# A change to a kernel

A Trainium2 kernel in raw Bass. Each change is traced through the code before it is run; then its result is given, and at the end why.

## The inputs

From the reference program:

~~~python
D_MODEL = 1024
BATCH = 1
SEQ = 1024
DEPTH = 2
EPS = 1e-5
ATTN_HEADS = 8
ATTN_KV_HEADS = 2
HEAD_DIM = 64
WINDOW = 128
ATTN_BLOCK = 128
ATTN_WIDTH = ATTN_HEADS * HEAD_DIM
KV_WIDTH = ATTN_KV_HEADS * HEAD_DIM
POOL_WINDOWS = (2, 4, 8, 16)
POOL_GROUPS = 4
POOL_WIDTH = D_MODEL // 2
POOL_GROUP_DIM = POOL_WIDTH // POOL_GROUPS
AP_IN = ATTN_WIDTH + 2 * KV_WIDTH + POOL_WIDTH
AP_OUT = ATTN_WIDTH + POOL_WIDTH
SSD_INNER = 2 * D_MODEL
SSD_HEAD_DIM = 64
SSD_HEADS = SSD_INNER // SSD_HEAD_DIM
SSD_GROUPS = 4
SSD_STATE = 128
SSD_CONV = 4
SSD_CHUNK = 128
SSD_CONV_DIM = SSD_INNER + 2 * SSD_GROUPS * SSD_STATE
SSD_IN = 2 * SSD_INNER + 2 * SSD_GROUPS * SSD_STATE + SSD_HEADS
FFN_HIDDEN = -(-8 * D_MODEL // (3 * 256)) * 256
N_EVEN = (DEPTH + 1) // 2
N_ODD = DEPTH // 2
kernel_name = "hybrid_swa_sink_pool_ssd_trunk"
_drawn_inputs = setup_inputs
def setup_inputs(seed: int = 0) -> dict:
    key = jax.random.key(seed)
    ks = jax.random.split(key, 24)
    f32 = jnp.float32
    def nrm(k, shape, scale):
        return jax.random.normal(k, shape, f32) * scale
    x = jax.random.normal(ks[0], (BATCH, SEQ, D_MODEL), f32)
    mix_norm_w = 1.0 + nrm(ks[1], (DEPTH, D_MODEL), 0.1)
    ap_w_in = nrm(ks[2], (N_EVEN, D_MODEL, AP_IN), D_MODEL ** -0.5)
    ap_sinks = nrm(ks[3], (N_EVEN, ATTN_HEADS), 0.5)
    pool_w = nrm(ks[4], (N_EVEN, POOL_GROUPS, POOL_GROUP_DIM, POOL_GROUP_DIM), POOL_GROUP_DIM ** -0.5)
    pool_scale = 1.0 + nrm(ks[5], (N_EVEN, POOL_WIDTH), 0.1)
    ap_w_out = nrm(ks[6], (N_EVEN, AP_OUT, D_MODEL), AP_OUT ** -0.5)
    ssd_w_in = nrm(ks[7], (N_ODD, D_MODEL, SSD_IN), D_MODEL ** -0.5)
    ssd_conv_w = nrm(ks[8], (N_ODD, SSD_CONV, SSD_CONV_DIM), SSD_CONV ** -0.5)
    ssd_conv_b = nrm(ks[9], (N_ODD, SSD_CONV_DIM), 0.02)
    dt0 = jnp.exp(jax.random.uniform(ks[10], (N_ODD, SSD_HEADS), f32, math.log(1e-3), math.log(1e-1)))
    ssd_dt_bias = dt0 + jnp.log(-jnp.expm1(-dt0))
    ssd_A_log = jnp.log(jax.random.uniform(ks[11], (N_ODD, SSD_HEADS), f32, 1.0, 16.0))
    ssd_D = 1.0 + nrm(ks[12], (N_ODD, SSD_HEADS), 0.1)
    ssd_norm_w = 1.0 + nrm(ks[13], (N_ODD, SSD_INNER), 0.1)
    ssd_w_out = nrm(ks[14], (N_ODD, SSD_INNER, D_MODEL), SSD_INNER ** -0.5)
    ffn_norm_w = 1.0 + nrm(ks[15], (DEPTH, D_MODEL), 0.1)
    w_gate = nrm(ks[16], (DEPTH, D_MODEL, FFN_HIDDEN), D_MODEL ** -0.5)
    w_up = nrm(ks[17], (DEPTH, D_MODEL, FFN_HIDDEN), D_MODEL ** -0.5)
    w_down = nrm(ks[18], (DEPTH, FFN_HIDDEN, D_MODEL), FFN_HIDDEN ** -0.5)
    final_norm_w = 1.0 + nrm(ks[19], (D_MODEL,), 0.1)
    return {"x": x, "mix_norm_w": mix_norm_w, "ap_w_in": ap_w_in, "ap_sinks": ap_sinks,
            "pool_w": pool_w, "pool_scale": pool_scale, "ap_w_out": ap_w_out,
            "ssd_w_in": ssd_w_in, "ssd_conv_w": ssd_conv_w, "ssd_conv_b": ssd_conv_b,
            "ssd_dt_bias": ssd_dt_bias, "ssd_A_log": ssd_A_log, "ssd_D": ssd_D,
            "ssd_norm_w": ssd_norm_w, "ssd_w_out": ssd_w_out, "ffn_norm_w": ffn_norm_w,
            "w_gate": w_gate, "w_up": w_up, "w_down": w_down, "final_norm_w": final_norm_w}
def setup_inputs(seed=0):
    import zlib
    import numpy as np
    out = dict(_drawn_inputs(seed))
    spreads = {}
    factors = {'ap_sinks': 8.0, 'ssd_conv_b': 2.99}
    for name, (base, spread) in spreads.items():
        noise = np.random.default_rng([zlib.crc32(name.encode()), seed]).standard_normal(out[name].shape)
        drawn = base * np.exp(spread * noise) if base else spread * noise
        out[name] = __import__('jax').numpy.asarray(drawn.astype(out[name].dtype))
    for name, factor in factors.items():
        out[name] = (out[name] * factor).astype(out[name].dtype)
    return out
~~~

## The kernel

This version passes the check below. Parts that the changes do not touch are left out, as marked.

~~~python
from contextlib import ExitStack
import concourse.bass as bass
from concourse import mybir
F32 = mybir.dt.float32
F32R = mybir.dt.float32r
ALU = mybir.AluOpType
ACT = mybir.ActivationFunctionType
AX_X = mybir.AxisListType.X
P = 128
EPS = 1e-5
NEG = -1e30
WINDOWS = (2, 4, 8, 16)
# ... lines 13 to 17 left out
BANK = 512
# ... lines 19 to 22 left out
    def count(self, name, more=0):
        v = self.n[name] + more
        return v if self.i is None or not self.per.get(name) else self.i * self.per[name] + v
# ... lines 26 to 35 left out
class Order:
    def __init__(self, names):
        self.at = {name: i + 1 for i, name in enumerate(names)}
        assert len(self.at) == len(names)
        self.total, self.seen = len(names), 0
    def count(self, layer, *name):
        return layer * self.total + self.at[name]
# ... lines 43 to 49 stand in the diff
          ssd_conv_b, ssd_dt_bias, ssd_A_log, ssd_D, ssd_norm_w, ssd_w_out, ffn_norm_w, w_gate, w_up,
          w_down, final_norm_w, out):
    S, DM = x.shape[1], x.shape[2]
    NT = S // P
    NK = DM // P
# ... lines 55 to 59 left out
    NP = NF // FB
# ... lines 61 to 63 left out
    G = 4
    HG = SH // G
    BG = INNER // P // G
    CONV = ssd_conv_w.shape[1]
# ... lines 68 to 83 left out
    with ExitStack() as ctx:
# ... lines 85 to 88 left out
        xres = sb("xres", [P, NT, DM])
# ... lines 90 to 120 left out
        ps = ctx.enter_context(nc.psum_tensor("ps", [P, 8, BANK], F32))
# ... lines 122 to 125 left out
        def f(ap):
            return ap.bitcast(F32)
# ... lines 128 to 176 left out
        comb_hi = at("comb_hi", 0, [H2, S], F32R)
        comb_val, comb_lo = at("comb_val", 8 * S, [H2, S]), at("comb_lo", 8 * S, [H2, S], F32R)
        t4_hi = at("t4_hi", 4 * S, [H2, BANK], F32R)
        t4_val, t4_lo = at("t4_val", 6 * S, [H2, BANK]), at("t4_lo", 6 * S, [H2, BANK], F32R)
# ... lines 181 to 188 left out
        h_set = work[:, 7 * BANK:14 * BANK]
# ... lines 190 to 205 left out
        parked_x = nc.dram_tensor("parked_x", (NT, P, DM), F32, kind="Internal").ap()
        hidden = nc.dram_tensor("hidden", (NP, P, 7 * BANK), F32, kind="Internal").ap()
# ... lines 208 to 246 left out
        class Piece:
            def __init__(self, n, i=None, per=0, turns=1):
# ... lines 249 to 252 left out
                def back(m, which):
# ... lines 254 to 258 left out
                def parts(m):
# ... lines 260 to 262 left out
            def count(self, more=0):
                return self.n + more if self.i is None else self.i * self.per + (self.n + more)
# ... lines 265 to 270 left out
        hi_order = Order([(0, n) for n in ("M1g", "M2g", "M5g", "M1u", "M2u", "M3g", "M6g", "M7g", "M4g", "M5u",
                                           "M6u", "M3u", "M7u")]
                         + [(1, "M1g"), (0, "M4u")] + [(1, n) for n in ("M2g", "M5g", "M6g", "M3g", "M7g")]
                         + [(p + s, n) for p in range(1, NP)
                            for s, n in ((0, "M1u"), (0, "M4g"), (0, "M2u"), (0, "M5u"), (0, "M6u"), (0, "M3u"),
                                         (0, "M7u"), (1, "M1g"), (0, "M4u"), (1, "M2g"), (1, "M5g"), (1, "M6g"),
                                         (1, "M3g"), (1, "M7g")) if p + s < NP])
        lo_order = Order([(0, n) for n in ("M1g", "M2g", "M5g", "M1u", "M2u", "M3g", "M6g", "M7g", "M4g",
                                           "M5u", "M6u", "M3u", "M7u")]
                         + [(1, "M1g"), (0, "M4u")] + [(1, n) for n in ("M2g", "M5g", "M6g", "M3g", "M7g")]
                         + [(p + s, n) for p in range(1, NP)
                            for s, n in ((0, "M1u"), (0, "M4g"), (0, "M2u"), (0, "M5u"), (0, "M6u"), (0, "M3u"),
                                         (0, "M7u"), (1, "M1g"), (0, "M4u"), (1, "M2g"), (1, "M5g"), (1, "M6g"),
                                         (1, "M3g"), (1, "M7g")) if p + s < NP])
        sum_order = Order([(p, m, n) for p in range(NP) for m in "gu" for n in (5, 6, 3, 7)])
        copy_order = Order([(0, n) for n in ("M1g", "M1u", "M5g", "M6g", "M5u", "M6u")]
                           + [(p, n) for p in range(1, NP) for n in ("M1g", "M5g", "M6g", "M1u", "M5u", "M6u")])
        c_order = Order([(0, n) for n in ("11g", "11u", "half12g", "12g", "22g", "12u", "22u")]
                        + [(p, n) for p in range(1, NP) for n in ("11g", "12g", "22g", "11u", "12u", "22u")])
        silu_order = Order([(p, n) for p in range(NP) for n in ("11", "12", "22", "21")])
        h_order = Order([(p, n) for p in range(NP) for n in ("11", "12", "22", "21", "S1", "S2", "S4", "S3")])
        comb_val_order = Order([(n, i) for i in range(4) for n in ("T1", "T2", "T3", "T4")])
        comb_hi_order = Order([("B11", 0), ("B21", 0), ("B11", 1), ("B21", 1), ("B11", 2), ("B21", 2), ("B12", 0), ("B22", 0),
                               ("T1", 0), ("B11", 3), ("B21", 3), ("T2", 0), ("T3", 0),
                               ("B12", 1), ("B22", 1), ("T1", 1), ("B12", 2), ("B22", 2), ("T2", 1), ("T1", 2),
# ... lines 296 to 304 stand in the diff
        add_order = Order([(n, t_, first, half) for n in DOWN for t_ in range(4) for first, half in ADDS_TO[n]])
        DOWN_ADDS = ("M5", "M6", "M4", "M7")
        d_order = Order([(j, p) for j, n in enumerate(DOWN) if n in DOWN_ADDS for p in range(NP)])
        SLICES = len(DOWN) * NP
        DMAS = {"M1": 2, "M2": 2, "M5": 3, "M6": 2, "M4": 1, "M7": 2, "M3": 1}
        def slice_dmas(j, p):
            return DMAS[DOWN[j]] + (DOWN[j] == "M4" and p == NP - 1)
        def ring_count(layer, j, p):
            s = j * NP + p
            per_layer = sum(slice_dmas(q // NP, q % NP) for q in range(SLICES) if place(q) == place(s))
            return 16 * (layer * per_layer
                         + sum(slice_dmas(q // NP, q % NP) for q in range(s + 1) if place(q) == place(s)))
# ... lines 317 to 326 left out
        def down_count(layer, j, p, t_=3):
# ... lines 328 to 334 left out
        x_loaded = [sem(f"x_loaded{t}") for t in range(NT)]
# ... lines 336 to 351 left out
        comb_val_ready, comb_hi_done, comb_lo_done = sem("comb_val_ready"), sem("comb_hi_done"), sem("comb_lo_done")
        comb_pool_done = sem("comb_pool_done")
# ... lines 354 to 356 left out
        gate_ready, h_ready, h_stored = sem("gate_ready"), sem("h_ready"), sem("h_stored")
# ... lines 358 to 389 left out
        def _(sp):
            def load(piece, *srcs):
                if piece.raw_back is not None:
                    sp.wait_ge(lo_done, piece.count(1 - piece.raw_back))
                dst = raw[piece.raw]
                if len(srcs) == 2 and srcs[0].shape[0] == P:
                    v = dst[:, :].rearrange("p (k c) -> p k c", c=P)
                    for h, s in enumerate(srcs):
                        sp.dma_start(v[:, :, h * HEAD_DIM:(h + 1) * HEAD_DIM], s).then_inc(raw_ready[piece.raw], 16)
                elif len(srcs) == 2:
                    for h, s in enumerate(srcs):
                        sp.dma_start(dst[h * HEAD_DIM:(h + 1) * HEAD_DIM, :], s).then_inc(raw_ready[piece.raw], 16)
                else:
                    s = srcs[0]
                    d = dst[:, :] if len(s.shape) == 2 else dst[:, :].rearrange("p (k c) -> p k c", c=P)
                    sp.dma_start(d, s).then_inc(raw_ready[piece.raw], 16)
            NB = CC // P
            def load_constants():
                for dst, src in ((stage[0:CONV * NB, 0, :], ssd_conv_w[0].rearrange("t (b p) -> (t b) p", p=P)),
# ... lines 409 to 414 left out
                    sp.dma_start(dst, src).then_inc(const_loaded, 16)
# ... lines 416 to 421 left out
            def load_x(tt):
                sp.dma_start(xres[:, tt, :], x[0, tt * P:(tt + 1) * P, :]).then_inc(x_loaded[tt], 16)
# ... lines 424 to 435 left out
            def ffn(layer):
# ... lines 437 to 441 left out
                def store_hidden(p):
                    sp.wait_ge(h_ready, h_order.count(layer, p, "S3"))
                    sp.dma_start(hidden[p], h_set).then_inc(h_stored, 16)
                sp.wait_ge(lo_done, NPIECES if layer else NA)
                load_wv("g", 0)
                sp.wait_ge(out_full, 2 * NT * (1 + layer * G))
                load_wv("u", 0)
                for p in range(NP):
                    if p + 1 < NP:
                        sp.wait_ge(p_lo_done, lo_order.count(layer, p, "M4g"))
                        load_wv("g", p + 1)
                    if p:
                        store_hidden(p - 1)
                    sp.wait_ge(p_lo_done, lo_order.count(layer, p, "M4u"))
                    if p + 1 < NP:
                        load_wv("u", p + 1)
                def load_slice(j, p):
                    s, n = j * NP + p, DOWN[j]
                    i = place(s)
                    if s in (3, 4):
                        sp.wait_ge(product_full, product_order.count(layer, NP - 1, "M7u"))
# ... lines 463 to 469 stand in the diff
                    if n == "M1":
                        load_d(d_val[i][:, :], 0, 0)
                    elif n == "M2":
                        load_d(d21[p] if p < NP - 1 else d_val[i][:, :], 1, 0)
                    elif n == "M5":
                        load_d(d12[p], 0, 1)
                        load_d(d_val[i][:, :], 0, 0)
                    elif n == "M6":
                        load_d(d22[p], 1, 1)
                    elif n == "M4" and p == NP - 1:
                        load_d(d_val[i][:, :], 1, 0)
                    elif n == "M7":
# ... lines 482 to 498 stand in the diff
            rows = ssd_w_out[0].rearrange("(j p) n -> p j n", p=P)
            def ssd_group(g):
                piece = in_group(g)
                firsts = [g + bc_, g + cc_] + [g * BG + xc + b for b in range(BG)] + [g * BG + zc + b for b in range(BG)]
                def load_decay(c):
                    if c >= 2:
                        sp.wait_ge(ydiag_full, t.count("chunk", c - 1))
                    src = decay_sums[g:g + 1, c, :] if isinstance(g, int) else decay_sums[bass.ds(g, 1), c, :]
                    sp.dma_start(mdec[c % 2][:, :, :].rearrange("p h l -> p (h l)"), src.to_broadcast([P, HG * P]))\
                        .then_inc(decay_loaded[c % 2], 16)
                for k in range(GP):
# ... lines 510 to 514 left out
                    if k == 7:
                        sp.wait_ge(sums_stored, 16)
                        load_decay(0)
                    if k == 8:
                        sp.wait_ge(silu_done, t.count("silu", NCB - 1))
# ... lines 520 to 532 left out
        def _(pool):
# ... lines 534 to 552 left out
            def lo(piece):
                pool.wait_ge(hi_done, piece.count(1))
                pool.tensor_tensor(w_lo[piece.slot][:, :], raw[piece.raw][:, :], f(w_hi[piece.slot][:, :]),
                                   ALU.subtract).then_inc(lo_done, 1)
# ... lines 557 to 568 left out
            def ffn(layer):
                def p_lo_of(p, mn):
                    m, n = mn[2], int(mn[1])
                    pool.wait_ge(p_hi_done, hi_order.count(layer, p, mn))
                    v = wv[m]
                    src = {1: v[:, 0:H2, 0:P], 2: v[:, H2:, 0:P], 4: v[:, H2:, P:]}.get(n, p_val[n][:, :, :])
                    pool.tensor_tensor(p_lo[n][:, :, :], src, f(p_hi[n][:, :, :]), ALU.subtract).then_inc(p_lo_done, 1)
                    lo_order.step(layer, p, mn)
                def w_sum(p, m, n):
                    v = wv[m]
                    a11, a12, a21, a22 = v[:, 0:H2, 0:P], v[:, H2:, 0:P], v[:, 0:H2, P:], v[:, H2:, P:]
                    if n == 5:
                        pool.wait_ge(wv_loaded[m], 16 * (layer * NP + p + 1))
                    if m == "u":
                        pool.wait_ge(product_full, product_order.count(layer, p, f"M{n}g"))
                    elif p:
                        pool.wait_ge(product_full, product_order.count(layer, p - 1, f"M{n}u"))
                    elif n == 5 and layer == 0:
                        pool.wait_ge(po_full, 2 * NT)
                    elif n == 5:
                        pool.wait_ge(y_split, 2 * BG * G)
                    else:
                        pool.wait_ge(out_full, 2 * NT * (1 + layer * G))
                    if n == 6:
                        pool.wait_ge(sum_ready, sum_order.count(layer, p, m, 5))
                    if n == 3:
                        pool.wait_ge(sum_ready, sum_order.count(layer, p, m, 6))
                    a, b, op = {5: (a21, a22, ALU.add), 6: (p_val[5][:, :, :], a11, ALU.subtract),
                                3: (a12, p_val[6][:, :, :], ALU.subtract), 7: (a11, a21, ALU.subtract)}[n]
                    pool.tensor_tensor(p_val[n][:, :, :], a, b, op).then_inc(sum_ready, 1)
                    sum_order.step(layer, p, m, n)
                def tail_lo3(i):
                    cols = slice(BANK + i * P, BANK + (i + 1) * P)
                    pool.wait_ge(comb_hi_done, comb_hi_order.count(layer, "T3", i))
# ... lines 603 to 614 stand in the diff
                tail_lo3(0)
                w_sum(0, "g", 6)
                p_lo_of(0, "M5g")
                w_sum(0, "g", 3)
# ... lines 619 to 632 stand in the diff
                    w_sum(p, m, 6)
                    p_lo_of(p, "M5" + m)
                    w_sum(p, m, 3)
                    p_lo_of(p, "M6" + m)
                    p_lo_of(p, "M3" + m)
                    w_sum(p, m, 7)
                    p_lo_of(p, "M7" + m)
                sums_and_lo(0, "u")
                for p in range(1, NP + 1):
                    if p < NP:
                        p_lo_of(p, "M1g")
                    p_lo_of(p - 1, "M4u")
                    if p < NP:
                        p_lo_of(p, "M2g")
                        sums_and_lo(p, "g")
                        p_lo_of(p, "M1u")
                        p_lo_of(p, "M4g")
                        p_lo_of(p, "M2u")
# ... lines 651 to 659 left out
            pool.tensor_tensor(wdt_lo[:, :, :], wdt[:, :, :], f(wdt_hi[:, :, :]), ALU.subtract).then_inc(wdt_split, 1)
# ... lines 661 to 700 left out
        def _(act):
            def load_norm_w(dst, w):
                act.dma_start(dst[:, :], w.rearrange("(a n) -> a n", a=1).to_broadcast([P, DM])).then_inc(norm_w_loaded, 16)
            for tt in (1, 2):
                act.dma_start(xres[:, tt, :], x[0, tt * P:(tt + 1) * P, :]).then_inc(x_loaded[tt], 16)
# ... lines 706 to 711 left out
            def square(tt, waste):
                act.activation(waste, xres[:, tt, :], ACT.Square, accum_out=ssq[:, tt:tt + 1]).then_inc(ssq_ready, 1)
# ... lines 714 to 741 left out
            norm(lambda tt: act.wait_ge(x_loaded[tt], 16), {1: Piece(0), 3: Piece(1), 5: Piece(2), 7: Piece(3)},
# ... lines 743 to 782 left out
            def ffn(layer):
                def p_hi_of(p, mn):
                    m, n = mn[2], int(mn[1])
                    if m == "u":
                        act.wait_ge(product_full, product_order.count(layer, p, f"M{n}g"))
                    elif p:
                        act.wait_ge(product_full, product_order.count(layer, p - 1, f"M{n}u"))
                    elif n not in (1, 2, 5):
                        act.wait_ge(out_full, 2 * NT * (1 + layer * G))
                    v = wv[m]
                    if n in (1, 2, 4):
                        act.wait_ge(wv_loaded[m], 16 * (layer * NP + p + 1))
                        src = {1: v[:, 0:H2, 0:P], 2: v[:, H2:, 0:P], 4: v[:, H2:, P:]}[n]
                    else:
                        act.wait_ge(sum_ready, sum_order.count(layer, p, m, n))
                        src = p_val[n][:, :, :]
                    act.activation(p_hi[n][:, :, :], src, ACT.Copy).then_inc(p_hi_done, 1)
                    hi_order.step(layer, p, mn)
                o, n_norm = t.n["out"], 1 + 2 * layer
                def split(ins, *name):
                    ins.then_inc(comb_hi_done, 1)
                    comb_hi_order.step(layer, *name)
                def xhi(tt):
                    q, cols = TILE_ORDER.index(tt), slice(tt * P, (tt + 1) * P)
# ... lines 807 to 811 left out
                    lo_k, hi_k = (banks[:, r, :].rearrange("p (k c) -> p k c", c=P) for r in range(2))
                    split(act.activation(comb_val[:, :, cols], lo_k, ACT.Copy), "B11", tt)
                    split(act.activation(t4_val[:, :, cols], hi_k, ACT.Copy), "B21", tt)
                def tail_first(i):
                    lo_k, hi_k = (tail_banks(layer, i)[:, r, :].rearrange("p (k c) -> p k c", c=P) for r in range(2))
                    cols = slice(BANK + i * P, BANK + (i + 1) * P)
                    act.wait_ge(turn_full, NT * layer + TILE_ORDER.index(4 + i) + 1)
                    split(act.activation(comb_val[:, :, cols], lo_k, ACT.Copy), "B12", i)
                    split(act.activation(xn_hi[:, H2:, cols], hi_k, ACT.Copy), "B22", i)
                def tail_hi1(i):
                    cols = slice(BANK + i * P, BANK + (i + 1) * P)
                    act.wait_ge(comb_val_ready, comb_val_order.count(layer, "T1", i))
                    split(act.activation(xn_hi[:, 0:H2, cols], t1_val[:, :, cols], ACT.Copy), "T1", i)
                def tail_hi2(i):
                    cols = slice(i * P, (i + 1) * P)
                    act.wait_ge(comb_val_ready, comb_val_order.count(layer, "T2", i))
                    split(act.activation(comb_hi[:, :, cols], comb_val[:, :, cols], ACT.Copy), "T2", i)
                def tail_hi3(i):
                    cols = slice(BANK + i * P, BANK + (i + 1) * P)
                    act.wait_ge(comb_val_ready, comb_val_order.count(layer, "T3", i))
                    split(act.activation(comb_hi[:, :, cols], comb_val[:, :, cols], ACT.Copy), "T3", i)
                def tail_hi4(i):
                    cols = slice(i * P, (i + 1) * P)
                    act.wait_ge(comb_val_ready, comb_val_order.count(layer, "T4", i))
                    split(act.activation(t4_hi[:, :, cols], t4_val[:, :, cols], ACT.Copy), "T4", i)
                def park_and_square(q):
# ... lines 838 to 844 left out
                    act.dma_start(parked_x[tt], xres[:, tt, :]).then_inc(parked[q % 2], 16)
# ... lines 846 to 848 left out
                for q in range(6):
                    if q >= 3:
                        xhi(TILE_ORDER[q - 3])
                    park_and_square(q)
                    if q == 2:
                        p_hi_of(0, "M1g")
                    if q == 3:
                        p_hi_of(0, "M2g")
                    if q == 4:
                        p_hi_of(0, "M5g")
                tail_first(0)
                tail_hi1(0)
                park_and_square(6)
                xhi(3)
                tail_hi2(0)
                tail_hi3(0)
# ... lines 865 to 876 stand in the diff
                tail_hi1(3)
                def copy_out(p, mn):
                    m, n = mn[2], int(mn[1])
                    bank, blk = {1: (bank_a(layer, m), "11"), 5: (bank_m5(p, m), "22"),
                                 6: (bank_a(layer, m), "12")}[n]
                    act.wait_ge(product_full, product_order.count(layer, p, mn))
                    if p:
                        act.wait_ge(h_ready, h_order.count(layer, p - 1, blk))
                    elif mn == "M1g":
                        for i in range(2):
                            act.wait_ge(parked[i], 16 * (layer + 1) * NT // 2)
                    act.activation((gv if m == "g" else uv)[blk], bank, ACT.Copy).then_inc(t_copied, 1)
                    copy_order.step(layer, p, mn)
                def silu(p, blk):
                    if blk == "21":
                        act.wait_ge(product_full, product_order.count(layer, p, "M4g"))
                        if p:
                            act.wait_ge(h_ready, h_order.count(layer, p - 1, "21"))
                        src = bank_a(layer, "g")
                    else:
                        act.wait_ge(c_ready, c_order.count(layer, p, blk + "g"))
                        src = gv[blk]
# ... lines 899 to 917 stand in the diff
                p_hi_of(0, "M7u")
                silu(0, "12")
                copy_out(0, "M5u")
                silu(0, "22")
                p_hi_of(1, "M1g")
                silu(0, "21")
                p_hi_of(0, "M4u")
                p_hi_of(1, "M2g")
                copy_out(0, "M6u")
                p_hi_of(1, "M5g")
                p_hi_of(1, "M6g")
                p_hi_of(1, "M3g")
                p_hi_of(1, "M7g")
                for p in range(1, NP):
                    last = p == NP - 1
                    copy_out(p, "M1g")
                    p_hi_of(p, "M1u")
                    p_hi_of(p, "M4g")
                    p_hi_of(p, "M2u")
# ... lines 937 to 991 left out
            def store(tt):
                act.wait_ge(final_ready, tt + 1)
                act.dma_start(out[0, tt * P:(tt + 1) * P, :], xres[:, tt, :]).then_inc(stored, 16)
# ... lines 995 to 1034 left out
            def ssd_group(g, last=False):
# ... lines 1036 to 1080 left out
                def split(b, h):
                    act.activation(sq[h][b][:, :], yx[:, b, h * BANK:(h + 1) * BANK], ACT.Square).then_inc(sq_ready, 1)
# ... lines 1083 to 1123 left out
        def _(pe):
# ... lines 1125 to 1168 left out
            def turn_free(layer, q):
                tt = TILE_ORDER[q]
                if tt < 4:
                    pe.wait_ge(t1_split, 4 * layer + sum(o < 4 for o in TILE_ORDER[:q + 1]))
                else:
                    pe.wait_ge(comb_lo_done, comb_lo_order.count(layer, "B22", tt - 4))
                    pe.wait_ge(comb_val_ready, comb_val_order.count(layer, "T3", tt - 4))
# ... lines 1176 to 1231 left out
            NB = CC // P
# ... lines 1233 to 1292 left out
            parts = [(xn_hi[:, b, :], xn_lo[:, b, :], Piece(14 + b).slot) for b in range(4)]
# ... lines 1294 to 1296 left out
            for n in range(4):
# ... lines 1298 to 1303 left out
                rows(early[n], n, parts[:2], last=False)
            pe.wait_ge(lo_done, NA)
            outputs(parts[2:], parts, early)
            def ffn(layer):
                def product(p, mn):
                    m, n = mn[2], int(mn[1])
                    pe.wait_ge(p_lo_done, lo_order.count(layer, p, mn))
                    if p == 0:
                        if mn == "M1g":
                            turn_free(layer, 4)
                        elif mn == "M1u":
                            turn_free(layer, 5)
                        elif mn == "M3g":
                            pe.wait_ge(comb_lo_done, comb_lo_order.count(layer, "B22", 3))
                            turn_free(layer, 6)
                        elif mn == "M5g":
                            pe.wait_ge(comb_lo_done, comb_lo_order.count(layer, "T1", 3))
                            turn_free(layer, 7)
# ... lines 1322 to 1330 stand in the diff
                        else:
                            pe.wait_ge(h_ready, h_order.count(layer, p - 1, "21"))
                    elif n == 2:
                        pe.wait_ge(c_ready, c_order.count(layer, p - 1, "11" + m))
                    elif n == 5:
# ... lines 1336 to 1338 left out
                    elif n == 3 and (p, m) != (0, "g"):
                        pe.wait_ge(t_copied, copy_order.count(layer, p, "M5" + m))
                    elif n == 7:
                        pe.wait_ge(t_copied, copy_order.count(layer, p, "M6" + m))
                    elif n == 4:
# ... lines 1344 to 1346 left out
                    starts = n in (1, 2, 5) or (p, mn) == (0, "M3g")
                    t1, t2 = slice(0, BANK), slice(BANK, S)
# ... lines 1349 to 1358 left out
                def down_slice(j, p):
# ... lines 1360 to 1363 left out
                    for t_ in range(4):
                        if p == 0 and j >= 2:
                            pe.wait_ge(down_added, add_order.count(layer, DOWN[j - 2], t_, *ADDS_TO[DOWN[j - 2]][-1]))
# ... lines 1367 to 1370 left out
                product(0, "M1g")
                ffn_T(layer, 6)
                product(0, "M2g")
                ffn_T(layer, 7)
                product(0, "M1u")
                product(0, "M2u")
                product(0, "M3g")
                product(0, "M5g")
# ... lines 1379 to 1386 stand in the diff
                    product(p, "M1g")
                    product(p - 1, "M4u")
                    product(p, "M2g")
                    product(p, "M5g")
                    product(p, "M6g")
                    product(p, "M3g")
                    product(p, "M7g")
                    product(p, "M1u")
                    product(p, "M4g")
                    product(p, "M2u")
                    product(p, "M5u")
                    product(p, "M6u")
                    product(p, "M3u")
                    product(p, "M7u")
# ... lines 1401 to 1403 left out
                product(NP - 1, "M4u")
                for s in range(1, SLICES):
                    if s == NP:
                        pe.wait_ge(h_ready, h_order.count(layer, NP - 1, "21"))
# ... lines 1408 to 1563 left out
        def _(dve):
            t = Tally(unit=0, out=0, tile=0, conv=0, z=0, chunk=0, half=0, carry=0, group=0, rms=0, tail=0,
                      step=0, xhi=0)
            def step(ins):
                ins.then_inc(step_done, 1)
                t.add("step")
                dve.wait_ge(step_done, t.count("step"))
# ... lines 1571 to 1632 left out
            def ffn(layer, outs):
                n_norm = 1 + 2 * layer
                def make(q):
                    normed(n_norm, TILE_ORDER[q], ffn_xn(q), norm_wf, q).then_inc(xn_ready, 1)
                def lo(tt):
                    q, tok = TILE_ORDER.index(tt), slice(tt * P, (tt + 1) * P)
                    dve.wait_ge(xn_hi_done, t.n["xhi"] + 1)
                    dve.wait_ge(comb_hi_done, comb_hi_order.count(layer, "B21", tt))
                    dve.tensor_tensor(xn_lo[:, :, tok], turn_banks(layer, q).rearrange("p a (b c) -> p (a b) c", c=P),
                                      f(xn_hi[:, :, tok]), ALU.subtract).then_inc(t1_split, 1)
# ... lines 1643 to 1646 left out
                def low(ins, *name):
                    ins.then_inc(comb_lo_done, 1)
                    comb_lo_order.step(layer, *name)
                def views(i):
                    lo_k, hi_k = (tail_banks(layer, i)[:, r, :].rearrange("p (k c) -> p k c", c=P) for r in range(2))
                    return lo_k, hi_k, slice(i * P, (i + 1) * P), slice(BANK + i * P, BANK + (i + 1) * P)
                def tail_t1(i):
                    lo_k, hi_k, c1, c2 = views(i)
                    dve.wait_ge(comb_hi_done, comb_hi_order.count(layer, "B12", i))
                    value(dve.tensor_tensor(t1_val[:, :, c2], lo_k, comb_val[:, :, c1], ALU.subtract), "T1", i)
                def tail_t2(i):
                    lo_k, hi_k, c1, c2 = views(i)
                    dve.wait_ge(comb_val_ready, comb_val_order.count(layer, "T1", i))
                    dve.wait_ge(comb_hi_done, comb_hi_order.count(layer, "B22", i))
                    value(dve.tensor_tensor(comb_val[:, :, c1], hi_k, t1_val[:, :, c2], ALU.subtract), "T2", i)
                def tail_t3(i):
                    lo_k, hi_k, c1, c2 = views(i)
                    value(dve.tensor_tensor(comb_val[:, :, c2], hi_k, comb_val[:, :, c2], ALU.subtract), "T3", i)
                def tail_b22(i):
                    lo_k, hi_k, c1, c2 = views(i)
                    low(dve.tensor_tensor(xn_lo[:, H2:, c2], hi_k, f(xn_hi[:, H2:, c2]), ALU.subtract), "B22", i)
                def tail_t4(i):
                    lo_k, hi_k, c1, c2 = views(i)
                    dve.wait_ge(comb_val_ready, comb_val_order.count(layer, "T2", i))
                    value(dve.tensor_tensor(t4_val[:, :, c1], t4_val[:, :, c1], comb_val[:, :, c1], ALU.subtract), "T4", i)
                def tail_lo1(i):
                    lo_k, hi_k, c1, c2 = views(i)
                    dve.wait_ge(comb_hi_done, comb_hi_order.count(layer, "T1", i))
                    low(dve.tensor_tensor(xn_lo[:, 0:H2, c2], t1_val[:, :, c2], f(xn_hi[:, 0:H2, c2]), ALU.subtract),
                        "T1", i)
                def tail_lo2(i):
                    lo_k, hi_k, c1, c2 = views(i)
# ... lines 1679 to 1684 stand in the diff
                        make(q - 1)
                    if q >= 3:
                        lo(TILE_ORDER[q - 3])
                tail_t1(0)
# ... lines 1689 to 1708 left out
                tail_t1(3)
                tail_b22(3)
                tail_t2(3)
                tail_lo1(3)
# ... lines 1713 to 1718 stand in the diff
                    n, c, bank = {"11": (2, 1, bank_b(layer, m)), "12": (3, 6, bank_c(m)), "22": (7, 5, bank_a(layer, m))}[blk]
                    if (p, blk, m) == (0, "12", "g"):
                        dve.wait_ge(t_copied, copy_order.count(layer, 0, "M6g"))
                        dve.tensor_tensor(tmp_of(blk, m), bank, tmp_of(blk, m), ALU.add).then_inc(c_ready, 1)
                        c_order.step(layer, 0, "half12g")
# ... lines 1724 to 1729 left out
                    c_order.step(layer, p, blk + m)
                def h_block(p, blk):
                    dve.wait_ge(gate_ready, silu_order.count(layer, p, blk))
                    if blk == "21":
                        dve.wait_ge(product_full, product_order.count(layer, p, "M4u"))
                        other = bank_a(layer, "u")
                    else:
                        dve.wait_ge(c_ready, c_order.count(layer, p, blk + "u"))
# ... lines 1738 to 1744 stand in the diff
                    dve.tensor_tensor(hv[blk], other, gv[blk], ALU.mult).then_inc(h_ready, 1)
                    h_order.step(layer, p, blk)
                def h_sum(p, dst, a, b, op, after):
                    dve.wait_ge(h_ready, h_order.count(layer, p, after))
                    dve.tensor_tensor(hv[dst], hv[a], hv[b], op).then_inc(h_ready, 1)
                    h_order.step(layer, p, dst)
                def h_sums(p):
                    h_block(p, "21")
                    h_sum(p, "S1", "11", "21", ALU.add, "21")
                    h_sum(p, "S2", "S1", "12", ALU.subtract, "S1")
                    h_sum(p, "S4", "22", "S2", ALU.subtract, "S2")
                    h_sum(p, "S3", "12", "11", ALU.subtract, "S2")
                def slice_sum(j, p):
                    n, i = DOWN[j], place(j * NP + p)
# ... lines 1759 to 1761 left out
                    if n == "M5":
                        ins = dve.tensor_tensor(d12[p], d12[p], d_val[i][:, :], ALU.subtract)
# ... lines 1764 to 1771 left out
                def slice_lo(j, p):
# ... lines 1773 to 1775 left out
                    dve.tensor_tensor(d_lo[i][:, :], down_operand(DOWN[j], p, i), f(d_hi[i][:, :]),
                                      ALU.subtract).then_inc(d_lo_done, 1)
                def add_down(n, t_, first, half):
# ... lines 1779 to 1781 left out
                    if n == "M1":
                        dve.wait_ge(x_loaded[tt], 16 * (layer + 2))
                    else:
                        dve.wait_ge(down_added, max(add_order.count(layer, q, t_, first, half) for q in DOWN[:j]
                                                    if (first, half) in ADDS_TO[q]))
                    dve.tensor_tensor(dst, down_banks(layer, j)[t_], dst, ALU.add).then_inc(down_added, 1)
                    add_order.step(layer, n, t_, first, half)
                def final(tt):
                    normed(4, tt, xres[:, tt, :], norm_wp).then_inc(final_ready, 1)
# ... lines 1791 to 1794 left out
                def plain_lo(tt):
                    tok = slice(tt * P, (tt + 1) * P)
                    dve.wait_ge(xn_hi_done, t.n["xhi"] + 1)
                    dve.tensor_tensor(xn_lo[:, :, tok], nt_banks(tt).rearrange("p a (b c) -> p (a b) c", c=P),
                                      f(xn_hi[:, :, tok]), ALU.subtract).then_inc(nt_split, 1)
# ... lines 1800 to 1805 stand in the diff
                c_block(0, "12", "u")
                h_block(0, "12")
                c_block(0, "22", "u")
                h_block(0, "22")
# ... lines 1810 to 1825 left out
                pending = [(n, t_, first, half) for n in DOWN[:-1] for t_ in range(4) for first, half in ADDS_TO[n]]
                taken = 0
                for s in range(4, SLICES):
# ... lines 1829 to 1832 left out
                    if j == 6:
                        if p in (4, 5):
                            for t_ in (2 * p - 8, 2 * p - 7):
                                add_down("M7", t_, 0, 0)
                                add_down("M7", t_, 0, 1)
                        if 6 <= p <= 9:
# ... lines 1839 to 1845 stand in the diff
                                taken += 1
                if layer:
                    for t_ in range(4):
                        add_down("M3", t_, 4, 1)
# ... lines 1850 to 1868 left out
            NB = CC // P
            c0, c1 = ps[:, 4, 0:(CONV + 1) * NB], ps[:, 4, P:P + G * BG + 4]
# ... lines 1871 to 1884 left out
            dve.tensor_copy(p_scale, c1[:, G * BG:G * BG + 4]).then_inc(const_ready, 1)
            for b in range(4):
# ... lines 1887 to 1900 left out
                dve.scalar_tensor_tensor(u[b][:, PAD + w:], src[:, PAD + w:], 1.0 / w, u[b][:, PAD + w:],
                                         ALU.mult, ALU.subtract).then_inc(d_ready, 1)
# ... lines 1903 to 1935 left out
            def v_lo(j):
# ... lines 1937 to 1939 left out
                dve.tensor_tensor(xn_lo[hd, 0:QH, tok], ps[hd, 6, :].rearrange("p (h q) -> p h q", q=P),
                                  f(xn_hi[hd, 0:QH, tok]), ALU.subtract).then_inc(cat_done, 1)
# ... lines 1942 to 1995 left out
            dve.tensor_tensor(flat_g(D[3][:, :, :].rearrange("p c s -> p (c s)")),
                              flat_g(D[7][:, :, :].rearrange("p c s -> p (c s)")), acs, ALU.subtract).then_inc(dts_v, 1)
            dve.wait_ge(dts_a, 6)
            def ssd_group(g, last=False):
# ... lines 2000 to 2031 left out
                def gate_first_half(b):
                    dve.wait_ge(z_done, t.count("z", BG + b + 1))
                    dve.tensor_tensor(yx[:, b, 0:BANK], ps[:, Z_BANKS[(BG + b) % 3], :], yx[:, b, 0:BANK], ALU.mult).then_inc(z_gated, 1)
# ... lines 2035 to 2075 left out
                def lo(b, h):
                    half = slice(h * BANK, (h + 1) * BANK)
                    dve.wait_ge(y_hi_done, t.count("z", BG * h + b + 1))
                    dve.scalar_tensor_tensor(y_lo[:, b, half], yx[:, b, half], gc[:, GC_NW + b:GC_NW + b + 1],
                                             f(y_hi[:, b, half]), ALU.mult, ALU.subtract).then_inc(y_split, 1)
                def gate_second_half(b):
                    dve.tensor_tensor(yx[:, b, BANK:], zs[b][:, :], yx[:, b, BANK:], ALU.mult).then_inc(z_gated, 1)
# ... lines 2083 to 2137 left out
~~~

## The check

Each version is built for the chip and then run in the instruction-level simulator with its race detector on. The run must end, and the outputs must be finite and agree with the reference within bounds. A version can fail by a data race, a semaphore race, a deadlock, NaN or inf, wrong values, a read of memory that it has not written, or a refusal by the build. The simulator fills memory that was never written with NaN and refuses most reads of bytes that still belong to an earlier tile. The race detector takes semaphore waits and drains, with what follows from them, as order. Queue order serves between TensorE's matmuls and transposes, except in the row-tile case below; on another engine it does not order a compute instruction's write after an earlier compute instruction's read, whatever the distance. It also counts as data races, when nothing orders them, two engines on one PSUM bank and 32-partition quadrant, reads included; two matmuls from different row tiles of one tiling mode into one bank and quadrant; and two Pool instructions in which different Q7 cores both read or both write the same 16 partitions, the cores being counted from each operand's start partition. A wait on an engine's compute instruction covers its earlier compute instructions. Most reads of SBUF or PSUM bytes last written under another tensor's name are refused, padding included.

## Change 1, to the kernel above

~~~diff
--- before.py
+++ after.py
@@ -43,7 +43,7 @@
     def step(self, layer, *name):
         self.seen += 1
         assert self.seen == self.count(layer, *name), (self.seen, layer, name)
-FIRST_PAIR = ("M1g", "M2g", "M1u", "M2u", "M3g", "M5g", "M6g", "M7g", "M5u", "M4g", "M6u", "M3u", "M7u")
+FIRST_PAIR = ("M1g", "M2g", "M1u", "M2u", "M3g", "M5g", "M6g", "M7g", "M5u", "M6u", "M4g", "M3u", "M7u")
 TILE_ORDER = (0, 1, 2, 4, 3, 5, 6, 7)
 NEXT_PAIR = ("M2g", "M5g", "M6g", "M3g", "M7g", "M1u", "M4g", "M2u", "M5u", "M6u", "M3u", "M7u")
 def trunk(nc, x, mix_norm_w, ap_w_in, ap_sinks, pool_w, pool_scale, ap_w_out, ssd_w_in, ssd_conv_w,
@@ -296,9 +296,9 @@
                                ("B12", 3), ("B22", 3), ("T2", 2), ("T1", 3), ("T3", 1), ("T3", 2),
                                ("T2", 3), ("T3", 3), ("T4", 0), ("T4", 1), ("T4", 2), ("T4", 3)])
         comb_lo_order = Order([("B22", 0), ("T1", 0), ("T2", 0), ("B22", 1), ("T1", 1), ("T2", 1),
-                               ("B22", 2), ("T1", 2), ("T2", 2), ("B22", 3), ("T1", 3), ("T2", 3)])
-        comb_pool_order = Order([("T3lo", 0), ("T3lo", 1), ("T3lo", 2), ("T3lo", 3),
-                                 ("T4lo", 0), ("T4lo", 1), ("T4lo", 2), ("T4lo", 3)])
+                               ("B22", 2), ("T1", 2), ("T2", 2), ("B22", 3), ("T1", 3), ("T2", 3),
+                               ("T3", 3), ("T4", 0), ("T4", 1), ("T4", 2), ("T4", 3)])
+        comb_pool_order = Order([("T3lo", 0), ("T3lo", 1), ("T3lo", 2)])
         DOWN = ("M1", "M2", "M5", "M6", "M4", "M7", "M3")
         ADDS_TO = {"M1": ((4, 0), (4, 1), (0, 0), (0, 1)), "M2": ((4, 0),), "M5": ((4, 1), (0, 1)),
                    "M6": ((4, 1), (0, 0), (0, 1)), "M4": ((0, 0),), "M7": ((0, 0), (0, 1)), "M3": ((4, 1),)}
@@ -463,7 +463,7 @@
                     elif s >= RING:
                         sp.wait_ge(down_full, down_count(layer, 0, s - RING))
                     if j == 0:
-                        sp.wait_ge(h_stored, 16 * (layer * NP + p + 1))
+                        sp.wait_ge(h_stored, 16 * (layer * (NP + 6) + p + 1 + (p == NP - 1)))
                     sp.dma_start(s_val[i][:, :], hidden[p][:, j * BANK:(j + 1) * BANK]).then_inc(ring_loaded[i], 16)
                     def load_d(dst, row, half):
                         sp.dma_start(dst, wd[2 * p + row, :, half * BANK:(half + 1) * BANK]).then_inc(ring_loaded[i], 16)
@@ -482,17 +482,22 @@
                         load_d(d_val[i][:, :], 0, 1)
                 for p in range(5):
                     load_slice(0, p)
-                store_hidden(NP - 1)
-                back = [4, 0, 5, 1, 6, 2, 7, 3]
+                sp.wait_ge(h_ready, h_order.count(layer, NP - 1, "S3"))
+                parts = {5: (0, 2), 10: (2, 4), 11: (4, 6), 12: (6, 7)}
+                back = {6: 0, 8: 1, 9: 2, 14: 4, 15: 5, 17: 6, 19: 7, 21: 3}
                 for s in range(5, SLICES):
                     load_slice(s // NP, s % NP)
-                    if 7 <= s < 7 + 2 * NT and s % 2:
-                        i = (s - 7) // 2
-                        q = TILE_ORDER.index(back[i])
+                    if s in parts:
+                        for b in range(*parts[s]):
+                            sp.dma_start(hidden[NP - 1][:, b * BANK:(b + 1) * BANK], h_set[:, b * BANK:(b + 1) * BANK])\
+                                .then_inc(h_stored, 16)
+                    if s in back:
+                        tt = back[s]
+                        q = TILE_ORDER.index(tt)
                         sp.wait_ge(parked[q % 2], 16 * (layer * NT // 2 + q // 2 + 1))
-                        if i == 0:
-                            sp.wait_ge(h_stored, 16 * (layer + 1) * NP)
-                        sp.dma_start(xres[:, back[i], :], parked_x[back[i]]).then_inc(x_loaded[back[i]], 16)
+                        if s == 14:
+                            sp.wait_ge(h_stored, 16 * (layer + 1) * (NP + 6))
+                        sp.dma_start(xres[:, tt, :], parked_x[tt]).then_inc(x_loaded[tt], 16)
             ffn(0)
             w_in = ssd_w_in[0]
             blocks = w_in[:, 0:(dtc // P) * P].rearrange("(k p) (j c) -> p k j c", p=P, c=P)
@@ -603,12 +608,6 @@
                     pool.tensor_tensor(comb_lo[:, :, cols], comb_val[:, :, cols], f(comb_hi[:, :, cols]), ALU.subtract)\
                         .then_inc(comb_pool_done, 1)
                     comb_pool_order.step(layer, "T3lo", i)
-                def tail_lo4(i):
-                    cols = slice(i * P, (i + 1) * P)
-                    pool.wait_ge(comb_hi_done, comb_hi_order.count(layer, "T4", i))
-                    pool.tensor_tensor(t4_lo[:, :, cols], t4_val[:, :, cols], f(t4_hi[:, :, cols]), ALU.subtract)\
-                        .then_inc(comb_pool_done, 1)
-                    comb_pool_order.step(layer, "T4lo", i)
                 p_lo_of(0, "M1g")
                 p_lo_of(0, "M2g")
                 w_sum(0, "g", 5)
@@ -619,14 +618,11 @@
                 p_lo_of(0, "M1u")
                 p_lo_of(0, "M2u")
                 p_lo_of(0, "M3g")
+                w_sum(0, "g", 7)
                 p_lo_of(0, "M6g")
+                p_lo_of(0, "M7g")
                 tail_lo3(1)
                 tail_lo3(2)
-                w_sum(0, "g", 7)
-                p_lo_of(0, "M7g")
-                tail_lo3(3)
-                for i in range(4):
-                    tail_lo4(i)
                 p_lo_of(0, "M4g")
                 def sums_and_lo(p, m):
                     w_sum(p, m, 5)
@@ -865,12 +861,12 @@
                 tail_first(1)
                 park_and_square(7)
                 t.add("out", 2 * NT)
+                p_hi_of(0, "M1u")
                 tail_hi1(1)
                 tail_first(2)
-                p_hi_of(0, "M1u")
                 tail_hi2(1)
+                p_hi_of(0, "M2u")
                 tail_hi1(2)
-                p_hi_of(0, "M2u")
                 tail_first(3)
                 tail_hi2(2)
                 p_hi_of(0, "M3g")
@@ -899,19 +895,19 @@
                     act.activation(gv[blk], src, ACT.Silu).then_inc(gate_ready, 1)
                     silu_order.step(layer, p, blk)
                 copy_out(0, "M1g")
+                p_hi_of(0, "M6g")
                 tail_hi3(1)
                 tail_hi3(2)
-                p_hi_of(0, "M6g")
                 tail_hi2(3)
+                p_hi_of(0, "M7g")
                 tail_hi3(3)
-                p_hi_of(0, "M7g")
                 copy_out(0, "M1u")
                 p_hi_of(0, "M4g")
                 copy_out(0, "M5g")
                 for i in range(4):
                     tail_hi4(i)
+                copy_out(0, "M6g")
                 p_hi_of(0, "M5u")
-                copy_out(0, "M6g")
                 p_hi_of(0, "M6u")
                 silu(0, "11")
                 p_hi_of(0, "M3u")
@@ -1322,9 +1318,10 @@
                         elif mn == "M6g":
                             pe.wait_ge(comb_lo_done, comb_lo_order.count(layer, "T2", 3))
                         elif mn == "M7g":
-                            pe.wait_ge(comb_pool_done, comb_pool_order.count(layer, "T3lo", 3))
+                            pe.wait_ge(comb_pool_done, comb_pool_order.count(layer, "T3lo", 2))
+                            pe.wait_ge(comb_lo_done, comb_lo_order.count(layer, "T3", 3))
                         elif mn == "M4g":
-                            pe.wait_ge(comb_pool_done, comb_pool_order.count(layer, "T4lo", 3))
+                            pe.wait_ge(comb_lo_done, comb_lo_order.count(layer, "T4", 3))
                     elif n == 1:
                         if m == "g":
                             pe.wait_ge(gate_ready, silu_order.count(layer, p - 1, "21"))
@@ -1379,8 +1376,8 @@
                 product(0, "M6g")
                 product(0, "M7g")
                 product(0, "M5u")
+                product(0, "M6u")
                 product(0, "M4g")
-                product(0, "M6u")
                 product(0, "M3u")
                 product(0, "M7u")
                 for p in range(1, NP):
@@ -1679,6 +1676,15 @@
                     dve.wait_ge(comb_hi_done, comb_hi_order.count(layer, "T2", i))
                     low(dve.tensor_tensor(comb_lo[:, :, c1], comb_val[:, :, c1], f(comb_hi[:, :, c1]), ALU.subtract),
                         "T2", i)
+                def tail_lo3(i):
+                    lo_k, hi_k, c1, c2 = views(i)
+                    dve.wait_ge(comb_hi_done, comb_hi_order.count(layer, "T3", i))
+                    low(dve.tensor_tensor(comb_lo[:, :, c2], comb_val[:, :, c2], f(comb_hi[:, :, c2]), ALU.subtract),
+                        "T3", i)
+                def tail_lo4(i):
+                    lo_k, hi_k, c1, c2 = views(i)
+                    dve.wait_ge(comb_hi_done, comb_hi_order.count(layer, "T4", i))
+                    low(dve.tensor_tensor(t4_lo[:, :, c1], t4_val[:, :, c1], f(t4_hi[:, :, c1]), ALU.subtract), "T4", i)
                 for q in range(6):
                     outs(q)
                     if q >= 1:
@@ -1713,6 +1719,7 @@
                 tail_t3(3)
                 tail_t4(3)
                 tail_lo2(3)
+                tail_lo3(3)
                 def tmp_of(blk, m):
                     return (gv if m == "g" else uv)[blk]
                 def c_block(p, blk, m):
@@ -1738,7 +1745,7 @@
                         other = uv[blk]
                     if blk == "11":
                         if p:
-                            dve.wait_ge(h_stored, 16 * (layer * NP + p))
+                            dve.wait_ge(h_stored, 16 * (layer * (NP + 6) + p))
                         else:
                             for i in range(2):
                                 dve.wait_ge(parked[i], 16 * (layer + 1) * NT // 2)
@@ -1800,6 +1807,8 @@
                     t.add("xhi")
                 c_block(0, "11", "g")
                 c_block(0, "11", "u")
+                for i in range(4):
+                    tail_lo4(i)
                 c_block(0, "12", "g")
                 h_block(0, "11")
                 c_block(0, "22", "g")
@@ -1839,7 +1848,7 @@
                             (final if layer else plain)(p - 6)
                         if p >= 7 and not layer:
                             plain_lo(p - 7)
-                    elif p >= 4 or taken < sum(4 * len(ADDS_TO[n]) for n in DOWN[:max(j - 1, 0)]):
+                    elif p >= (7 if j == 1 else 4) or taken < sum(4 * len(ADDS_TO[n]) for n in DOWN[:max(j - 1, 0)]):
                         for _ in range(3):
                             if taken < sum(4 * len(ADDS_TO[n]) for n in DOWN[:j]):
                                 add_down(*pending[taken])
~~~

### Trace

1. Hunks in order.
 - `FIRST_PAIR`: M6u moves before M4g.
 - Orders: `comb_lo_order` grows from 12 to 17 per layer (T3/3 and T4/0..3). `comb_pool_order` shrinks to T3lo 0..2.
 - SP: the `h_stored` counts use NP+6 per layer. The last hidden store is cut into 7 pieces (s = 5, 10, 11, 12). The x reloads get a new schedule.
 - Pool: `tail_lo4` and `tail_lo3(3)` go, and `w_sum(0,"g",7)` moves up.
 - ACT: M1u, M2u, M6g and M7g hi parts and copy M6g move up.
 - PE: M7g and M4g wait on `comb_lo_done`, and M6u goes before M4g.
 - DVE: `tail_lo3(3)` and `tail_lo4(0..3)` are added, the `h_stored` wait is recounted, and M1 adds start at p = 7 of j = 1.

2. Do the orders still match the issue order?
 - hi: ACT issues M1g M2g M5g M1u M2u M3g M6g M7g M4g M5u M6u M3u M7u, which is `hi_order`.
 - lo: Pool issues M3g, M6g, M7g, M4g, which agrees with `lo_order`. Sums go 5, 6, 3, 7.
 - comb_hi after T3/0: first(1), hi1(1), first(2), hi2(1), hi1(2), first(3), hi2(2), hi1(3), hi3(1), hi3(2), hi2(3), hi3(3), hi4. This is the printed list.
 - copies: M1g M1u M5g M6g M5u M6u, equal to `copy_order`.
 - comb_lo: `tail_lo2(3)`, then T3/3, then T4/0..3.
 - PE: M5u, M6u, M4g matches `FIRST_PAIR`. No assert trips.

3. Low parts moved to DVE. `comb_lo` shares offset 8*S with `comb_val`, and `t4_lo` shares 6*S with `t4_val`, so both are in-place. The other reader of T3/3 is ACT's `tail_hi3(3)`. `dve.wait_ge(comb_hi_done, ... "T3", i)` covers it. That ACT instruction waited for `comb_val_ready` T3/3, so DVE's own earlier read and write of the slice are ordered too. T4 closes the same way through `tail_hi4`. The operands are SBUF F32/F32R of equal shape, all at partition 0.

4. PE readers. M7g needs T3 low for tiles 0..3: `comb_pool_done` at T3lo 2 gives 0, 1, 2, and `comb_lo_done` at T3/3 gives 3. M4g needs T4 low 0..3, and waiting for T4/3 covers the earlier DVE ones. In layer 1 the counts are 17 + index and 3 + index, consistent with the totals.

5. Does M6u before M4g cycle? M6u needs its low part. Pool's `w_sum(0,"u",6)` waits for product M6g, and `p_hi_of(0,"M6u")` sits on ACT before any silu. M4g needs T4 low on DVE, which waits for ACT's hi4 after `copy_out(0,"M5g")`, needing product M5g. `silu(0,"21")` waits for M4g. Nothing ahead of M6u on ACT or Pool needs M4g, so no cycle. M6u goes to `bank_a(layer,"u")` and M4g to `bank_a(layer,"g")`. The lines of PE's n == 6 and n == 4 waits are partly left out.

6. DVE position of `tail_lo4`: after c_block 11g and 11u. 11u needs product M2u and copy M1u, and copy M1u precedes hi4 on ACT. Copy M6g follows hi4 and does not depend on tail_lo4. M7g needs only `tail_lo3(3)`, earlier still. T3/3 hi sits behind p_hi M7g, which needs `w_sum(0,"g",7)`. Pool runs that right after lo M3g, whose hi is earlier on ACT. No ring closes.

7. `w_sum` 7 before lo M6g writes `p_val[7]`; lo M6g reads `p_val[6]`. These are indexed by product. The allocation is left out, so no fault can rest on it.

8. M1u's hi now stands before `tail_hi1(1)`. It waits for product M1g, which needs `turn_free(layer,4)`: tile 3, `t1_split` 4, so DVE's `lo(3)`. That needs xhi(3), earlier on ACT. Would DVE wait for T1/1 hi before `lo(3)`? Those DVE lines are left out; no printed line shows it. M2u's hi waits for M2g, behind `ffn_T(layer,6)`. `tail_first(2)`, ahead of it before and after the change, already needs that transpose.

9. Hidden stores. Here FFN_HIDDEN = 2816 and NF = 22, and FB = 2 gives NP = 11 (the FB line is left out; the DVE loop's p up to 9 and beyond fits). Stores 0..9 give 160, then 7 pieces give 272 = 16*17, which matches NP+6. At s = 5 SP has waited for `h_ready` S3 of the last pair. That follows DVE's `h_stored` 160, so older stores have landed. Pieces 0 and 1 raise it to 192. At s = 10 the wait is 16*(10+1+1) = 192, exactly all that was issued, because pieces 2 and 3 are issued after `load_slice(0,10)`. Neither a partial landing nor a self-deadlock is possible: the Trainium skill's DMA page warns that in-flight DMAs on one semaphore can fill each other's count, but here the wait asks for the full total.

10. Later readers of hidden[10]: s = 21 (j = 1) reads block 1, landed by the 192 wait. s = 32 reads block 2, after the wait for 272 at s = 14. Middle trips s = 6..9 wait for 112..160, already reached. Layer 1: base 272, DVE p = 1 waits for 288, the first store there.

11. Reloads. The removed wait at s = 7 protected `h_set` = work 7*BANK..14*BANK. If work lies over xres (the line is left out; the parked waits suggest it), `h_set` spans 3584..7167: half of tile 3 and tiles 4, 5, 6. Tiles 0, 1, 2 end at 3072 and are reloaded at s = 6, 8, 9. Other users there would be gv/uv; the S3 wait covers DVE's reads of them, and their ACT writes through `gate_ready` and `c_ready`. Tiles 4, 5, 6, 7, 3 follow the 272 wait at s = 14. All eight tiles appear once.

12. Adds. DVE starts at s = 18, three per slice: tiles 4,4,0 / 0,5,5 / 1,1,6 / 6,2,2 / 7,7,3, then at s = 23 tile 3 and two M2 adds. The latest reload, tile 3, is issued after `load_slice` 21; its add is at s = 22. PE at s = 22 waits for M1's adds, ending at s = 23 on DVE. Can DVE reach 23? Its ring slot needs an older slice, s - RING; slots 0..4 preloaded suggest 18, long before 22. M2's products end at s = 21, so its adds at 23 do not need PE's 22. All 44 adds through M4 fit before j = 6.

13. Weighing. Counts, orders and in-place writes close on printed lines. The riskiest new access is the early reload of xres tiles 0..2, closed by `sp.wait_ge(h_ready, h_order.count(layer, NP - 1, "S3"))`. The residual risk is a deadlock through the unseen DVE order at M1u. The forecast is a pass.

Verdict before the run: it passes the check (chance of passing: 79 in 100).

### Result

The version passed the check. It also gave the right result on a Trainium2 chip.

## Why change 1 passed

A near version failed with a semaphore race:

~~~text
SemaphoreRace: SP (I-365) waits for semaphore $160 h_stored >= 192, which can be met by SP (I-337) (incremented it to 176), SP (I-338) (incremented it to 192) and also by SP (I-361) (incremented it to 240), SP (I-362) (incremented it to 256): on hardware the wait may pass after either.
~~~

From that version to this one:

~~~diff
--- before.py
+++ after.py
@@ -484,9 +484,10 @@
                     load_slice(0, p)
                 sp.wait_ge(h_ready, h_order.count(layer, NP - 1, "S3"))
-                back = {6: 0, 8: 1, 10: 2, 12: 4, 14: 5, 16: 6, 18: 7, 20: 3}
+                parts = {5: (0, 2), 10: (2, 4), 11: (4, 6), 12: (6, 7)}
+                back = {6: 0, 8: 1, 9: 2, 14: 4, 15: 5, 17: 6, 19: 7, 21: 3}
                 for s in range(5, SLICES):
                     load_slice(s // NP, s % NP)
-                    if s in (5, 7, 9, 11):
-                        for b in range(s - 5, min(s - 3, 7)):
+                    if s in parts:
+                        for b in range(*parts[s]):
                             sp.dma_start(hidden[NP - 1][:, b * BANK:(b + 1) * BANK], h_set[:, b * BANK:(b + 1) * BANK])\
                                 .then_inc(h_stored, 16)
@@ -495,5 +496,5 @@
                         q = TILE_ORDER.index(tt)
                         sp.wait_ge(parked[q % 2], 16 * (layer * NT // 2 + q // 2 + 1))
-                        if s == 12:
+                        if s == 14:
                             sp.wait_ge(h_stored, 16 * (layer + 1) * (NP + 6))
                         sp.dma_start(xres[:, tt, :], parked_x[tt]).then_inc(x_loaded[tt], 16)
~~~

The wait that could most easily break is in `load_slice(0, 10)`: `sp.wait_ge(h_stored, 16 * (layer * (NP + 6) + p + 1 + (p == NP - 1)))`, which is 192 in layer 0. The ten earlier hidden stores give 160, and pieces 0 and 1, issued at s = 5, give 192.

`parts = {5: (0, 2), 10: (2, 4), 11: (4, 6), 12: (6, 7)}` adds nothing more until s = 10. There `load_slice` runs before the pieces of its own trip, so 192 is the whole issued total and cannot be reached by any other set of increments.

The near version stored pieces at s = 5, 7, 9 and 11. Six were issued before that wait, for a total of 256. The message names the increments to 240 and 256 as able to meet `>= 192`; by count these are pieces 4 and 5.

The rule is that a DMA wait is safe when it asks for everything issued on its semaphore, or when each increment it leaves out is ordered after those it counts, as with the waits for 112 to 160 at s = 6 to 9. It comes from the message and from the Trainium skill's DMA page on DMAs that share a semaphore.

The 272 wait at s = 14 follows the last piece at s = 12. The earlier stores are settled because SP waits for `h_ready` S3, behind DVE's `h_stored` 160.

The trace in hindsight. The forecast was right. Step 9 decided it: 192 is "exactly all that was issued", since pieces 2 and 3 follow `load_slice(0,10)`. Recounted: 16*(10+1+1) = 192, 16*17 = 272, layer 1's first DVE wait 288, 44 adds. Step 13 names the early reload of tiles 0..2 as riskiest, although the near version failed at the wait of step 9. Steps 5, 7, 8, 11 and 12 lean partly on left-out lines: PE's bank waits, the allocation of `p_val`, the place of DVE's `lo(3)`, the overlay of `work` on `xres`, and RING. The pass and the chip run show no failure from these, though the overlay itself stays unprinted.

To carry over. When one DMA store is cut into pieces on a shared semaphore, check for each wait that its value equals everything issued by then, or that each increment it leaves out is ordered after those it counts. A piece issued early, before a lower wait and not ordered after the increments that wait counts, can meet that wait in place of the piece it needs.
